# A change to a kernel

A Trainium2 kernel in Tile. Each change is traced through the code before it is run; then its result is given, and at the end why.

## The inputs

From the reference program:

~~~python
D_MODEL = 1024
BATCH = 1
SEQ = 512
DEPTH = 1
DEC_BATCH = 8
DEC_SEQ = 1
PAST_LEN = 256
PAGE_SIZE = 128
N_MEM = 256
SSM_WIDTH = D_MODEL // 2
SSM_GROUP = 16
SSM_GROUPS = SSM_WIDTH // SSM_GROUP
SSM_STATE = 64
ATT_HEAD_DIM = 64
ATT_HEADS_PER_GROUP = 4
DIL_PAIRS = ((128, 1), (512, 4), (2048, 16))
N_DIL = len(DIL_PAIRS)
ATT_HEADS = N_DIL * ATT_HEADS_PER_GROUP
ATT_WIDTH = ATT_HEADS * ATT_HEAD_DIM
ATT_OUT_WIDTH = ATT_HEADS_PER_GROUP * ATT_HEAD_DIM
MEM_HEADS = 4
MEM_HEAD_DIM = 128
MEM_WIDTH = MEM_HEADS * MEM_HEAD_DIM
N_BRANCH = 3
IN_WIDTH = SSM_WIDTH + 3 * ATT_WIDTH + MEM_WIDTH + N_BRANCH * D_MODEL
D_FF = 2816
CONV_W = 3
EPS = 1e-6
kernel_name = 'hybrid_s5_dilated_alibi_memxattn_convffn_step'
~~~

## The kernel

This version passes the check below. Parts that the changes do not touch are left out, as marked.

~~~python
import contextlib
import numpy as np
from concourse import bass, mybir
F32 = mybir.dt.float32
F32R = mybir.dt.float32r
I32 = mybir.dt.int32
AF = mybir.ActivationFunctionType
OP = mybir.AluOpType
AX = mybir.AxisListType
PSUM = bass.MemoryType.PSUM
DRAM = bass.MemoryType.DRAM
P = 128
D = 1024
KB = 8
SEQ = 512
NS = 8
NT = SEQ + NS
HN = NT // 2
C0 = 512 - HN
NMEM = 256
DFF = 2816
FB = DFF // P
EPS = 1e-6
NEG = -1e30
MSC = 128.0 ** -0.5
MAGIC = 12582912.0
RSQ = 1597463007.0
EARLY = 4
DK = ((0, 8), (8, 15), (15, 22))
DEBUG = False
PRIO = 600
WARM = 10
LOWP = 800
def build(nc, tc, I, O):
    V, A, G, T, S = nc.vector, nc.scalar, nc.gpsimd, nc.tensor, nc.sync
    prio = [0]
    def urgent():
        return tc.high_priority(offset=prio[0]) if prio[0] else contextlib.nullcontext()
    def f32(ap):
        return ap.bitcast(F32)
    def pool(name, bufs=1, **kw):
        cm = tc.tile_pool(name=name, bufs=bufs, **kw)
        return cm, cm.__enter__()
    def close(cm):
        cm.__exit__(None, None, None)
    def tt(e, o, a, b, op):
        e.tensor_tensor(o, a, b, op)
    def stt(o, a, s, b, op0, op1):
        V.scalar_tensor_tensor(o, a, s, b, op0, op1)
    base = []
    def keep(*a, **kw):
        cm, p = pool(*a, **kw)
        base.append(cm)
        return p
    cp = keep("const")
# ... lines 56 to 59 left out
    def ps_small(name):
        return pss.tile([P, 512], F32, tag="s", name=name)
    def ps_dense(name):
        return psd.tile([P, 1024], F32, tag="d", name=name)
    ones = cp.tile([P, P], F32, name="ones")
    V.memset(ones, 1.0)
    warm = cp.tile([P, 1], F32, name="warm")
    A.copy(warm, ones[:, 0:1])
    gv = cp.tile([P, 4, KB], F32, name="gv")
    S.dma_start(gv, I["gv"])
    ident = cp.tile([P, P], F32, name="ident")
    rstd = cp.tile([P, NT], F32, name="rstd")
    def weights():
        for f in range(4):
            yield f"mk{f}", I["wmk"][f]
        for c in range(4):
            yield f"mv{c}", I["wmv"][c]
        for i in range(26):
            yield f"in{i}", I["wi"][i]
        def ssm(d):
            yield f"in{26 + d}", I["wi"][26 + d]
            yield f"glu{d}", I["wglu"][d]
# ... lines 82 to 101 left out
    def wload():
        try:
            name, src = next(wsrc)
        except StopIteration:
            return
        n = src.shape[-1]
        raw = wp.tile([P, 1024], F32, tag="wr", name=f"wr_{name}")
        cuts = (0, n // 2, n) if name == "mk0" else (0, n)
        hi = wp.tile([P, 1024], F32R, tag="wh", name=f"wh_{name}")
        lo = wp.tile([P, 1024], F32R, tag="wl", name=f"wl_{name}")
        for a, b in zip(cuts, cuts[1:]):
            S.dma_start(raw[:, a:b], src[:, a:b])
        with urgent():
            for a, b in zip(cuts, cuts[1:]):
                A.copy(hi[:, a:b], raw[:, a:b])
                tt(V, lo[:, a:b], raw[:, a:b], f32(hi[:, a:b]), OP.subtract)
        wfly.append((name, hi, lo))
    def wget(name):
        if not wfly:
            wload()
        n, hi, lo = wfly.pop(0)
        assert n == name, (n, name)
        return hi, lo
    def wahead(n):
        while len(wfly) < n:
            k = len(wfly)
            wload()
            if len(wfly) == k:
                return
    HALVES = ((C0, 512, 0, HN), (512, 512 + HN, HN, NT))
    def dense(ps, w, k0, acts, first=True, last=True, halves=HALVES):
        hi, lo = w
        nk = len(acts)
        for i, (ah, al) in enumerate(acts):
            wh = hi[:, (k0 + i) * P:(k0 + i + 1) * P]
            wl = lo[:, (k0 + i) * P:(k0 + i + 1) * P]
            st = first and i == 0
            en = last and i == nk - 1
            for a, b, t0, t1 in halves:
                T.matmul(ps[:, a:b], lhsT=wh, rhs=ah[:, t0:t1], start=st, stop=False)
                T.matmul(ps[:, a:b], lhsT=wh, rhs=al[:, t0:t1], start=False, stop=False)
            for a, b, t0, t1 in halves:
                T.matmul(ps[:, a:b], lhsT=wl, rhs=ah[:, t0:t1], start=False, stop=en)
            side.pe(0.334 * len(halves))
        return ps
    ALL = slice(C0, C0 + NT)
    PR = slice(C0, C0 + SEQ)
    SM = slice(C0 + SEQ, C0 + NT)
    def split(hi, lo, src, g):
        A.activation(hi, src, AF.Identity, scale=g)
        stt(lo, src, g, f32(hi), OP.mult, OP.subtract)
    def tok_blocks(n):
        return [min(b * P, n - P) for b in range(-(-n // P))]
    def rms_stat(*a):
        with urgent():
            return rms_stat_(*a)
    def rms_bcast(*a):
        with urgent():
            return rms_bcast_(*a)
    def rms_stat_(pt, accs, n, name, pl):
        offs = tok_blocks(n)
        nb = len(offs)
        for i, acc in enumerate(accs):
            for b, o in enumerate(offs):
                T.matmul(pt[:, b:b + 1], lhsT=acc[:, o:o + P], rhs=ones[:, 0:1], start=(i == 0 and b == 0),
                         stop=(i == len(accs) - 1), skip_group_check=True)
        ms_ = pl.tile([P, nb], F32, name=f"{name}_ms")
        V.tensor_scalar(ms_, pt[:, :nb], 1.0 / D, EPS, OP.mult, OP.add)
        ri = pl.tile([P, nb], I32, name=f"{name}_ri")
        V.tensor_scalar(ri, ms_.bitcast(I32), -0.5, RSQ, OP.mult, OP.add)
        rt = ri.bitcast(F32)
        rq = pl.tile([P, nb], F32, name=f"{name}_rq")
        for _ in range(3):
            tt(V, rq, rt, rt, OP.mult)
            stt(rq, rq, -0.5, ms_, OP.mult, OP.mult)
            stt(rt, rq, 1.5, rt, OP.add, OP.mult)
        return rt
    def rms_bcast_(pbs, rt, n, out, name, pl):
        for b, o in enumerate(tok_blocks(n)):
            s = b * P
            e = min(n, s + P)
            dg = pl.tile([P, P], F32, tag=f"{name}_dg{b % 2}", name=f"{name}_dg{b}")
            V.tensor_scalar(dg, ident, rt[:, b:b + 1], None, OP.mult)
            pb = pbs[s // 512]
            c = s % 512
            T.matmul(pb[:, c:c + e - s], lhsT=ones, rhs=dg[:, s - o:e - o], start=True, stop=True)
        for i, pb in enumerate(pbs):
            w = min(512, n - 512 * i)
            V.tensor_copy(out[:, 512 * i:512 * i + w], pb[:, :w])
    class Side:
        def __init__(self):
            self.clock, self.tasks = 0.0, []
        def add(self, gen, delay=0.0):
            t = [self.clock + delay, gen]
            self.tasks.append(t)
            return t
        def pe(self, cost):
            end = self.clock + cost
            while self.tasks:
                t = min(self.tasks, key=lambda t: t[0])
                if t[0] > end:
# ... lines 203 to 212 left out
        def drain(self, what, tasks):
            t0 = self.clock
            while any(t in self.tasks for t in tasks):
                self.pe(1.0)
            if DEBUG:
                print(f"drain {what}: {self.clock - t0:.1f} at {self.clock:.1f}")
    side = Side()
    qk_cm, qkp = pool("qk", 1, side="right")
    qT = qkp.tile([P, 6, SEQ], F32, name="qT")
    kT = qkp.tile([P, 6, SEQ], F32, name="kT")
    m_cm, mp = pool("memkv", 1, side="right")
    qm = mp.tile([P, 4, SEQ], F32, name="qm")
    mkT = mp.tile([P, 4, NMEM], F32, name="mkT")
    mv = mp.tile([P, 2, 512], F32, name="mv")
    ms_cm, ms = pool("memstage", 1, side="right")
    memT = ms.tile([P, KB, NMEM], F32, name="memT")
    memh = ms.tile([P, KB, NMEM], F32R, name="memh")
    meml = ms.tile([P, KB, NMEM], F32R, name="meml")
    h_cm, hp = pool("h")
    xh = hp.tile([P, KB, NT], F32R, name="xh")
    xl = hp.tile([P, KB, NT], F32R, name="xl")
    z_cm, zp = pool("z")
    xt = zp.tile([P, KB, NT], F32, tag="zx", name="xt")
    qs = zp.tile([P, 6, NS], F32, name="qs")
    ks = zp.tile([P, 6, NS], F32, name="ks")
    vs = zp.tile([P, 2, 3, NS], F32, name="vs")
    qms = zp.tile([P, 4, NS], F32, name="qms")
    s5_cm, s5 = pool("s5")
    rc = s5.tile([P, 16, 64], F32, name="rc")
    rsn = s5.tile([P, 16, 64], F32, name="rsn")
    pwr = s5.tile([P, 9, 16], F32, name="pwr")
    pwi = s5.tile([P, 9, 16], F32, name="pwi")
    rwr = s5.tile([P, 8, 16], F32, name="rwr")
    rwi = s5.tile([P, 8, 16], F32, name="rwi")
    rho = s5.tile([P, 16], F32, name="rho")
    bbr = s5.tile([P, 16, 16], F32, name="bbr")
    bbi = s5.tile([P, 16, 16], F32, name="bbi")
    cri = s5.tile([P, 2, 16, 16], F32, name="cri")
    sdd = s5.tile([P, 4, 2, 16], F32, name="sdd")
    s0 = s5.tile([P, 2, 16, NS], F32, name="s0")
    sn = s5.tile([P, 2, 16, NS], F32, name="sn")
    pst = s5.tile([P, 2, 16], F32, name="pst")
    def s5_params():
        cm, q = pool("s5prm")
        cnt = [0]
        def tn(shape=(P, 16), dt=F32):
            cnt[0] += 1
            return q.tile(list(shape), dt, name=f"s5t{cnt[0]}")
        def ts(a, s1, op0, s2=None, op1=None):
            o = tn(a.shape)
            if op1 is None:
                V.tensor_scalar(o, a, s1, None, op0)
            else:
                V.tensor_scalar(o, a, s1, s2, op0, op1)
            return o
        def t2(a, b, op):
            o = tn(a.shape)
            tt(V, o, a, b, op)
            return o
        def t3(a, s, b, op0, op1):
            o = tn(a.shape)
            stt(o, a, s, b, op0, op1)
            return o
        def horner(x, cs):
            o = tn(x.shape)
            V.tensor_scalar(o, x, float(cs[0]), None, OP.mult)
            for c in cs[1:]:
                stt(o, o, float(c), x, OP.add, OP.mult)
            return o
        def rnd(x, c):
            t = ts(x, c, OP.mult, MAGIC, OP.add)
            return ts(t, MAGIC, OP.subtract)
        def exp(x):
            x = ts(x, -87.0, OP.max, 88.0, OP.min)
            n = rnd(x, 1.4426950408889634)
            r = t3(n, -0.693359375, x, OP.mult, OP.add)
            r = t3(n, 2.12194440e-4, r, OP.mult, OP.add)
            fact = [5040.0, 720.0, 120.0, 24.0, 6.0, 2.0, 1.0]
            p1 = horner(r, [1.0 / v for v in fact])
            e = tn(x.shape, I32)
            V.tensor_scalar(e, n, 127.0, 8388608.0, OP.add, OP.mult)
            return t3(p1, 1.0, e.bitcast(F32), OP.add, OP.mult)
        prm = tn((P, 3, 16))
        bri = tn((P, 2, 16, 16))
        with tc.high_priority(offset=LOWP):
            S.dma_start(prm, I["s5p"])
            S.dma_start(bri, I["s5c"][:, 2:4])
        are, aim = prm[:, 0], prm[:, 1]
        dt_ = exp(prm[:, 2])
        lam = tn((P, 32))
        tt(V, lam[:, 0:16], are, dt_, OP.mult)
        V.tensor_scalar(lam[:, 16:32], lam[:, 0:16], 8.0, None, OP.mult)
        mag = exp(lam)
        V.tensor_copy(rho, mag[:, 16:32])
        mag = mag[:, 0:16]
        th = tn((P, 112))
        tt(V, th[:, 0:16], aim, dt_, OP.mult)
        for i in range(6):
# ... lines 311 to 321 left out
        ch = ts(horner(z, cc), 1.0, OP.add)
        sth = t3(sh, 2.0, ch, OP.mult, OP.mult)
        s2 = t2(sh, sh, OP.mult)
        cth = ts(s2, -2.0, OP.mult, 1.0, OP.add)
        V.memset(pwr[:, 0], 1.0)
        V.memset(pwi[:, 0], 0.0)
        tt(V, pwr[:, 1], mag, cth[:, 0:16], OP.mult)
        tt(V, pwi[:, 1], mag, sth[:, 0:16], OP.mult)
        tmp = [tn((P, 4, 16)) for _ in range(2)]
        def cmul(e, orr, oi, ar, ai, br, bi, tm):
            tt(e, tm[0], ar, br, OP.mult)
            tt(e, tm[1], ai, bi, OP.mult)
            tt(e, orr, tm[0], tm[1], OP.subtract)
            tt(e, tm[0], ar, bi, OP.mult)
            tt(e, tm[1], ai, br, OP.mult)
            tt(e, oi, tm[0], tm[1], OP.add)
        for lo, m, by in ((1, 1, 1), (1, 2, 2), (1, 4, 4)):
            br = pwr[:, by:by + 1].broadcast_to([P, m, 16])
            bi = pwi[:, by:by + 1].broadcast_to([P, m, 16])
            cmul(V, pwr[:, by + 1:by + 1 + m], pwi[:, by + 1:by + 1 + m], pwr[:, lo:lo + m], pwi[:, lo:lo + m],
                 br, bi, [t[:, :m] for t in tmp])
        for i in range(8):
            G.tensor_copy(rwr[:, i], pwr[:, 7 - i])
            G.tensor_copy(rwi[:, i], pwi[:, 7 - i])
        am1 = ts(pwr[:, 1], -1.0, OP.add)
        den = t2(t2(are, are, OP.mult), t2(aim, aim, OP.mult), OP.add)
        rden = tn()
        V.reciprocal(rden, den)
        qr = t2(t2(t2(am1, are, OP.mult), t2(pwi[:, 1], aim, OP.mult), OP.add), rden, OP.mult)
        qi = t2(t2(t2(pwi[:, 1], are, OP.mult), t2(am1, aim, OP.mult), OP.subtract), rden, OP.mult)
        qrb = qr.unsqueeze(2).broadcast_to([P, 16, 16])
        qib = qi.unsqueeze(2).broadcast_to([P, 16, 16])
        ct = [tn((P, 16, 16)) for _ in range(2)]
        cmul(G, bbr, bbi, bri[:, 0], bri[:, 1], qrb, qib, ct)
        V.tensor_copy(rc[:, :, 0:1], cth[:, 16:32].unsqueeze(2))
        V.tensor_copy(rsn[:, :, 0:1], sth[:, 16:32].unsqueeze(2))
        btmp = [tn((P, 16, 32)) for _ in range(4)]
        for i in range(6):
            m = 2 ** i
            c0 = 16 * (i + 1)
            br = cth[:, c0:c0 + 16].unsqueeze(2).broadcast_to([P, 16, m])
            bi = sth[:, c0:c0 + 16].unsqueeze(2).broadcast_to([P, 16, m])
            a, b, c, d = (t[:, :, :m] for t in btmp)
            lr, li = rc[:, :, 0:m], rsn[:, :, 0:m]
            tt(G, a, lr, br, OP.mult)
            tt(G, b, li, bi, OP.mult)
            tt(G, rc[:, :, m:2 * m], a, b, OP.subtract)
            tt(V, c, lr, bi, OP.mult)
            tt(V, d, li, br, OP.mult)
            tt(V, rsn[:, :, m:2 * m], c, d, OP.add)
        close(cm)
    S.dma_start(memT[:, 0:2], I["memT"][:, 0:2])
    pw = ps_small("ps_warm")
    for _ in range(WARM):
        T.matmul(pw[:, 0:P], lhsT=ones, rhs=ones, start=True, stop=True)
    wload()
    for k in range(2, KB, 2):
# ... lines 379 to 385 left out
    macc = ms.tile([P, NMEM], F32, name="macc")
    msq = [ms.tile([P, NMEM], F32, name=f"msq{k}") for k in range(2)]
    xacc = ms.tile([P, NT], F32, name="xacc")
    def mem_squares():
        tt(G, macc, memT[:, 0], memT[:, 0], OP.mult)
        for k in range(1, KB):
            A.activation(msq[k % 2], memT[:, k], AF.Square)
            tt(G, macc, macc, msq[k % 2], OP.add)
    def x_part(k):
        S.dma_start(xt[:, k:k + 2], I["xT"][:, k:k + 2])
        for i in (k, k + 1):
            split(xh[:, i], xl[:, i], xt[:, i], gv[:, 0, i:i + 1])
            if i == 0:
                A.activation(xacc, xt[:, i], AF.Square)
            else:
                sq = ms.tile([P, NT], F32, tag=f"xsq{i % 2}", name=f"xsq{i}")
                A.activation(sq, xt[:, i], AF.Square)
                tt(G, xacc, xacc, sq, OP.add)
    pmk = []
    for f in range(4):
        w = wget(f"mk{f}")
        ps = ps_small(f"ps_mk{f}")
        for k in range(KB):
            wh = w[0][:, k * P:(k + 1) * P]
            wl = w[1][:, k * P:(k + 1) * P]
            T.matmul(ps[:, :NMEM], lhsT=wh, rhs=memh[:, k], start=(k == 0), stop=False)
            T.matmul(ps[:, :NMEM], lhsT=wh, rhs=meml[:, k], start=False, stop=False)
            T.matmul(ps[:, :NMEM], lhsT=wl, rhs=memh[:, k], start=False, stop=(k == KB - 1))
        pmk.append(ps)
        prio[0] = PRIO
        wahead(3)
        if f == 1:
            mem_squares()
        if f:
            x_part(2 * f - 2)
    pmv = ps_dense("ps_mv")
    pmr = ps_dense("ps_mr")
    mrs = ms.tile([P, NMEM], F32, name="mrs")
    mrt = None
    for c in range(4):
        w = wget(f"mv{c}")
        for kk in range(2):
            k = 2 * c + kk
            wh = w[0][:, kk * 512:(kk + 1) * 512]
            wl = w[1][:, kk * 512:(kk + 1) * 512]
            for b in range(2):
                bs = slice(b * P, (b + 1) * P)
                o = pmv[:, b * 512:(b + 1) * 512]
                T.matmul(o, lhsT=memh[:, k, bs], rhs=wh, start=(k == 0), stop=False)
                T.matmul(o, lhsT=memh[:, k, bs], rhs=wl, start=False, stop=False)
                T.matmul(o, lhsT=meml[:, k, bs], rhs=wh, start=False, stop=(k == KB - 1))
            side.pe(1.3)
        wahead(3)
        if c == 0:
# ... lines 440 to 443 left out
        if c == 0:
            mrt = rms_stat(pmr, [macc], NMEM, "mr", ms)
        if c == 1:
            rms_bcast([pmr[:, 512:1024]], mrt, NMEM, mrs, "mr", ms)
            for f in range(4):
                tt(V, mkT[:, f], pmk[f][:, :NMEM], mrs, OP.mult)
            S.dma_start(O["mkT"], mkT)
    s5done = {"tab": 0, "bat": 0}
    tabs = {}
    fl = "p a b -> p (a b)"
    fl3 = "p a b c -> p (a b c)"
    def bt(shape, tag, fb, n=1):
        return b5.tile(shape, F32, tag=f"{tag}{fb % n}", name=f"{tag}_{fb}")
    def s5_tables():
        for fb in range(4):
            while s5done["bat"] < fb - 1:
                yield 0, 2
            pr = slice(4 * fb, 4 * fb + 4)
            n9 = [P, 4, 9, 16]
            n8 = [P, 4, 8, 16]
            e1, e2 = bt(n9, "e1", fb, 2), bt(n9, "e2", fb, 2)
            gr, gi = bt(n8, "gr", fb), bt(n8, "gi", fb)
            ta = bt(n9, "ta", fb)
            cr = cri[:, 0, pr].unsqueeze(2).broadcast_to(n9)
            ci = cri[:, 1, pr].unsqueeze(2).broadcast_to(n9)
            wr = pwr[:, :, pr].rearrange("p n q -> p q n").unsqueeze(3).broadcast_to(n9)
            wi = pwi[:, :, pr].rearrange("p n q -> p q n").unsqueeze(3).broadcast_to(n9)
            br = bbr[:, pr].unsqueeze(2).broadcast_to(n8)
            bi = bbi[:, pr].unsqueeze(2).broadcast_to(n8)
            vr = rwr[:, :, pr].rearrange("p n q -> p q n").unsqueeze(3).broadcast_to(n8)
            vi = rwi[:, :, pr].rearrange("p n q -> p q n").unsqueeze(3).broadcast_to(n8)
            tt(V, gr, br, vr, OP.mult)
            tt(G, ta[:, :, 0:8], bi, vi, OP.mult)
            tt(V, gr, gr, ta[:, :, 0:8], OP.subtract)
            tt(V, gi, br, vi, OP.mult)
            ta = bt(n9, "tb", fb)
            tt(G, ta[:, :, 0:8], bi, vr, OP.mult)
            tt(V, gi, gi, ta[:, :, 0:8], OP.add)
            ta = bt(n9, "ta", fb)
            tt(G, e1, cr, wr, OP.mult)
            tt(G, ta, ci, wi, OP.mult)
            tt(V, e1, e1, ta, OP.subtract)
            ta = bt(n9, "tb", fb)
            tt(G, e2, cr, wi, OP.mult)
            tt(G, ta, ci, wr, OP.mult)
            stt(e2.rearrange(fl3), e2.rearrange(fl3), -1.0, ta.rearrange(fl3), OP.mult, OP.subtract)
            bp = bt([P, 2, 4, 32], "bp", fb)
            G.memset(bp, 0.0)
            G.tensor_copy(bp[:, 0, :, 0:16], bbr[:, pr])
            G.tensor_copy(bp[:, 1, :, 0:16], bbi[:, pr])
            kt = bt([P, 2, 240], "kt", fb)
            G.memset(kt[:, :, 0:112], 0.0)
            yield 0, 8
            gt = []
            for j, g in enumerate((gr, gi)):
                pt = ps_small(f"ps_gt{fb}{j}")
                for q in range(4):
                    T.transpose(pt[:, q * P:(q + 1) * P], g[:, q].rearrange(fl), ident)
                o = bt([P, 512], f"gt{j}", fb, 2)
                A.copy(o, pt)
                gt.append(o)
            yield 0.9, 5
            pk = ps_small(f"ps_k{fb}")
            for h in range(2):
                for q in range(4):
                    g = 4 * h + q
                    lp, g2 = g // 2, g % 2
                    rows = slice(64 * g2, 64 * g2 + 64)
                    o = pk[32 * q:32 * q + 32, h * P:(h + 1) * P]
                    T.matmul(o, lhsT=bp[rows, 0, lp], rhs=e1[rows, lp, 0:8].rearrange(fl), start=True, stop=False)
                    T.matmul(o, lhsT=bp[rows, 1, lp], rhs=e2[rows, lp, 0:8].rearrange(fl), start=False, stop=True)
            pkv = pk[:, 0:2 * P].rearrange("p (h x) -> p h x", h=2)
            A.copy(kt[:, :, 128:240], pkv[:, :, 16:128])
            tt(V, kt[:, :, 112:128], pkv[:, :, 0:16], sdd[:, fb], OP.add)
            yield 1.2, 2
            dk = dr.tile([16, 8, 240], F32, name=f"dk{fb}")
            dkv = dk.rearrange("c (h q) x -> q c h x", q=4)
            for q in range(4):
                S.dma_start(dkv[q], kt[32 * q:32 * q + 16])
            tm = bt([P, 8, P], "tm", fb, 2)
            for i in range(8):
                S.dma_start(tm[16 * i:16 * i + 16], dk[:, :, 112 - 16 * i:240 - 16 * i])
            yield 0, 10
            tabs[fb] = e1, e2, gt, tm
            s5done["tab"] = fb + 1
    def s5_batches():
        for fb in range(4):
            while s5done["tab"] <= fb or len(du) <= fb:
                yield 0, 2
            pr = slice(4 * fb, 4 * fb + 4)
            e1, e2, gt, tm = tabs[fb]
            ug = bt([P, 8, 80], "ug", fb)
            S.dma_start(ug, du[fb].rearrange("i (c g) x -> (i c) (g x)", g=8))
            yield 0, 4
            pvv = [ps_small(f"ps_v{fb}{j}") for j in range(2)]
            for lp in range(4):
                for j in range(2):
                    for g2 in range(2):
                        T.matmul(pvv[j][64 * g2:64 * g2 + 64, lp * 72:(lp + 1) * 72],
                                 lhsT=gt[j][:, lp * P + 64 * g2:lp * P + 64 * g2 + 64],
                                 rhs=ug[:, 2 * lp + g2, 8:80], start=True, stop=True)
            vr = bt([P, 4, 72], "vr", fb)
            vi = bt([P, 4, 72], "vi", fb)
            A.copy(vr.rearrange(fl), pvv[0][:, :288])
            A.copy(vi.rearrange(fl), pvv[1][:, :288])
            c_, s_ = rc[:, pr], rsn[:, pr]
            n64 = [P, 4, 64]
            tx = [bt(n64, f"tx{j}", fb) for j in range(4)]
            wr, wi = bt(n64, "wr", fb), bt(n64, "wi", fb)
            v0, v1 = vr[:, :, 0:64], vi[:, :, 0:64]
            tt(G, tx[0], v0, c_, OP.mult)
            tt(V, tx[1], v1, s_, OP.mult)
            tt(G, tx[2], v1, c_, OP.mult)
            tt(V, tx[3], v0, s_, OP.mult)
            tt(V, wr, tx[0], tx[1], OP.add)
            tt(V, wi, tx[2], tx[3], OP.subtract)
            rh = bt(n64, "rh", fb)
            V.tensor_copy(rh, rho[:, pr].unsqueeze(2).broadcast_to(n64))
            V.memset(rh[:, :, 0:1], 0.0)
            sr_, si_ = bt(n64, "sr", fb), bt(n64, "si", fb)
            V.tensor_tensor_scan(sr_.rearrange(fl), rh.rearrange(fl), wr.rearrange(fl), 0.0, OP.mult, OP.add)
            V.tensor_tensor_scan(si_.rearrange(fl), rh.rearrange(fl), wi.rearrange(fl), 0.0, OP.mult, OP.add)
            fr, fi = bt([P, 4, 73], "fr", fb), bt([P, 4, 73], "fi", fb)
            G.tensor_copy(fr[:, :, 0:8], s0[:, 0, pr])
            G.tensor_copy(fi[:, :, 0:8], s0[:, 1, pr])
            V.memset(fr[:, :, 8:9], 0.0)
            V.memset(fi[:, :, 8:9], 0.0)
            ty = [bt(n64, f"tx{j}", fb) for j in range(4)]
            tt(G, ty[0], sr_, c_, OP.mult)
            tt(V, ty[1], si_, s_, OP.mult)
            tt(G, ty[2], sr_, s_, OP.mult)
            tt(V, ty[3], si_, c_, OP.mult)
            tt(V, fr[:, :, 9:73], ty[0], ty[1], OP.subtract)
            tt(V, fi[:, :, 9:73], ty[2], ty[3], OP.add)
            G.tensor_copy(pst[:, 0, pr].unsqueeze(2), fr[:, :, 72:73])
            G.tensor_copy(pst[:, 1, pr].unsqueeze(2), fi[:, :, 72:73])
            n8 = [P, 4, NS]
            ar = pwr[:, 1, pr].unsqueeze(2).broadcast_to(n8)
            ai = pwi[:, 1, pr].unsqueeze(2).broadcast_to(n8)
            tz = [bt(n8, f"tz{j}", fb) for j in range(4)]
            tt(G, tz[0], ar, s0[:, 0, pr], OP.mult)
            tt(G, tz[1], ai, s0[:, 1, pr], OP.mult)
            tt(G, tz[2], ar, s0[:, 1, pr], OP.mult)
            tt(G, tz[3], ai, s0[:, 0, pr], OP.mult)
            tt(G, tz[0], tz[0], tz[1], OP.subtract)
            tt(G, tz[2], tz[2], tz[3], OP.add)
            tt(G, sn[:, 0, pr], vr[:, :, 64:72], tz[0], OP.add)
            tt(G, sn[:, 1, pr], vi[:, :, 64:72], tz[2], OP.add)
            yield 1.3, 12
            zg = bt([P, 8, 72], "zg", fb)
            for h in range(2):
                py = ps_small(f"ps_y{fb}{h}")
                rows = slice(64 * h, 64 * h + 64)
                for lp in range(4):
                    g = 2 * lp + h
                    o = py[:, lp * 72:(lp + 1) * 72]
                    T.matmul(o, lhsT=tm[:, g], rhs=ug[:, g, 0:72], start=True, stop=False)
                    T.matmul(o, lhsT=e1[rows, lp, 1:9].rearrange(fl), rhs=fr[rows, lp, 0:72], start=False, stop=False)
                    T.matmul(o, lhsT=e2[rows, lp, 1:9].rearrange(fl), rhs=fi[rows, lp, 0:72], start=False, stop=True)
                A.activation(zg.rearrange("p (l h) x -> p h l x", h=2)[:, h],
                             py[:, :288].rearrange("p (l x) -> p l x", l=4), AF.Gelu_apprx_tanh)
            s5done["bat"] = fb + 1
            s5t.append(side.add(s5_z(fb, zg), 5))
            yield 2.9, 0
    def s5_z(fb, zg):
        dz = dr.tile([8, P, 72], F32, name=f"dz{fb}")
        S.dma_start(dz.rearrange("i (c g) x -> (i c) (g x)", g=8), zg.rearrange(fl))
        zt = bt([P, 8, 72], "zt", fb)
        S.dma_start(zt, dz.rearrange("i p x -> p i x"))
        yield 0, 5
        hv = zh[:, fb, 0:512].rearrange("p (j i) -> p i j", i=8)
        lv = zl[:, fb, 0:512].rearrange("p (j i) -> p i j", i=8)
        A.copy(hv, zt[:, :, 8:72])
        tt(V, lv, zt[:, :, 8:72], f32(hv), OP.subtract)
        A.copy(zh[:, fb, 512:520], zt[:, 0, 0:8])
        tt(V, zl[:, fb, 512:520], zt[:, 0, 0:8], f32(zh[:, fb, 512:520]), OP.subtract)
    du = []
    xacts = [(xh[:, k], xl[:, k]) for k in range(KB)]
    def evac_u(fb, ps):
        with urgent():
            evac_u_(fb, ps)
    def evac_qk(*a):
        with urgent():
            evac_qk_(*a)
    def evac_u_(fb, ps):
        tt(V, ut[:, :, 8:72].rearrange("p i j -> p j i"), ps[:, PR].rearrange("p (j i) -> p j i", i=8),
           rstd[:, 0:512].rearrange("p (j i) -> p j i", i=8), OP.mult)
        tt(V, ut[:, 0, 0:8], ps[:, SM], rstd[:, 512:520], OP.mult)
        tt(V, ut[:, 7, 72:80], ps[:, SM], rstd[:, 512:520], OP.mult)
        d = dr.tile([8, P, 80], F32, name=f"du{fb}")
        S.dma_start(d.rearrange("i p x -> p i x"), ut)
        du.append(d)
    def dense_in(i, name):
        w = wget(f"in{i}")
        ps = dense(ps_dense(f"ps_{name}"), w, 0, xacts)
        wahead(3)
        return ps
    def evac_qk_(dst, smp, ps, ro):
        if ro:
            tt(V, dst.rearrange("p (r s) -> p s r", r=4), ps[:, PR].rearrange("p (s r) -> p s r", r=4),
               rstd[:, 0:512].rearrange("p (s r) -> p s r", r=4), OP.mult)
        else:
            tt(V, dst, ps[:, PR], rstd[:, 0:512], OP.mult)
        tt(V, smp, ps[:, SM], rstd[:, 512:520], OP.mult)
    with urgent():
        for b in range(2):
            V.tensor_scalar(mv[:, b], pmv[:, b * 512:(b + 1) * 512], mrt[:, b:b + 1], None, OP.mult)
    S.dma_start(O["mv"], mv)
    ptx = ps_small("ps_xr")
    xrt = rms_stat(ptx, [xacc], NT, "xr", ms)
    pu = dense_in(0, "u0")
    rms_bcast([ps_small("ps_xb0"), ps_small("ps_xb1")], xrt, NT, rstd, "xr", ms)
    close(ms_cm)
    zz = zp.tile([P, KB, NT], F32R, tag="zx", name="zz")
    zh, zl = zz[:, 0:4], zz[:, 4:8]
    ut_cm, utp = pool("ut", 1, side="right")
    ut = utp.tile([P, 8, 80], F32, name="ut")
    V.memset(ut, 0.0)
    b5 = None
    b5_cm = None
    s5t = []
    def s5_start():
        nonlocal b5, b5_cm
        b5_cm, b5 = pool("s5b")
        s5t.append(side.add(s5_tables()))
        s5t.append(side.add(s5_batches()))
        yield 0, 0
    s5t.append(side.add(s5_start()))
    for f in range(4):
        if f:
            pu = dense_in(f, f"u{f}")
        evac_u(f, pu)
    for j in range(4):
        evac_qk(qm[:, j], qms[:, j], dense_in(4 + j, f"qm{j}"), False)
    for f in range(6):
        evac_qk(kT[:, f], ks[:, f], dense_in(8 + f, f"k{f}"), f >= 2)
    S.dma_start(O["kT"], kT)
    S.dma_start(O["ksT"], ks)
    for f in range(6):
        evac_qk(qT[:, f], qs[:, f], dense_in(14 + f, f"q{f}"), f >= 2)
    side.drain("s5", s5t)
    S.dma_start(O["pst"], pst)
    S.dma_start(O["sst"], sn)
# ... lines 687 to 691 left out
    att = rp.tile([P, 2, NT], F32, name="att")
    omem = rp.tile([P, 4, NT], F32, name="omem")
    s2 = rp.tile([P, KB, NT], F32, name="s2")
    v_cm, vp = pool("v")
    vtok = vp.tile([P, 4, 768], F32, name="vtok")
    ma_cm, ma = pool("mematt", 2, side="right")
    def mem_prompt(j):
        pm = ma.tile([P, 4, NMEM], F32, tag="pm", name=f"pm{j}")
        mx, nm, dn, rd = (ma.tile([P, 4], F32, tag=f"m{x}", name=f"m{x}{j}") for x in ("mx", "nm", "dn", "rd"))
        for h in range(2):
            ps = ps_small(f"ps_ms{j}{h}")
            for b in range(2):
                T.matmul(ps[:, b * 256:(b + 1) * 256], lhsT=qm[:, j, (2 * h + b) * P:(2 * h + b + 1) * P],
                         rhs=mkT[:, j], start=True, stop=True)
            hs = slice(2 * h, 2 * h + 2)
            V.reduce_max(mx[:, hs], ps.rearrange("p (b m) -> p b m", b=2), axis=AX.X)
            V.tensor_scalar(nm[:, hs], mx[:, hs], -MSC, None, OP.mult)
            for b in range(2):
                c = 2 * h + b
                A.activation(pm[:, c], ps[:, b * 256:(b + 1) * 256], AF.Exp, bias=nm[:, c:c + 1], scale=MSC,
                             accum_out=dn[:, c:c + 1])
        V.reciprocal(rd, dn)
# ... lines 714 to 716 left out
        pt = ma.tile([P, 2, SEQ], F32, tag="pt", name=f"mpt{j}")
        for m in range(2):
# ... lines 719 to 721 left out
            if m:
                A.copy(pt[:, m], ps)
            else:
                V.tensor_copy(pt[:, m], ps)
        yield 0.9, 2
# ... lines 727 to 732 left out
    for f in range(6):
        ps = dense_in(20 + f, f"v{f}")
        vT = ev.tile([P, NT], F32, tag="e0", name=f"vT{f}")
        evac_qk(vT[:, 0:512], vs[:, f % 2, f // 2], ps, f >= 2)
        S.dma_start(O["vT"][:, f], vT[:, 0:512])
        def vtrans(f, vT):
            pt = ps_small(f"ps_vt{f}")
            for b in range(4):
                T.transpose(pt[:, b * P:(b + 1) * P], vT[:, b * P:(b + 1) * P], ident)
            A.copy(vtok[:, :, f * P:(f + 1) * P], pt.rearrange("p (b x) -> p b x", b=4))
            yield 0.5, 0
# ... lines 744 to 749 left out
    bias = at.tile([P, 4, 2, 256], F32, name="bias")
    S.dma_start(bias, I["bias"])
    sel = at.tile([P, 4, 32], F32, name="sel")
    S.dma_start(sel, I["sel"])
    bsel = at.tile([P, 4, P], F32, name="bsel")
    S.dma_start(bsel, I["bsel"])
    bm = at.tile([P, 4, 4, 2], F32, name="bm")
    S.dma_start(bm, I["bm"])
    def att_prompt(jp):
        md = at.tile([P, 2, 4, 2, 2], F32, tag="md", name=f"md{jp}")
        nm = at.tile([P, 2, 4, 2], F32, tag="nmx", name=f"nmx{jp}")
        pp = {}
        for b in range(4):
            for h in range(2):
# ... lines 764 to 776 left out
                for x in range(2):
                    c0 = 256 - nk if x == 0 else 0
                    p = at.tile([P, 256], F32, tag=f"p{h}{b}{x}", name=f"p{j}{b}{x}")
# ... lines 780 to 796 left out
        m1 = at.tile([P, 4, 2, 2], F32, tag="m1", name=f"m1{jp}")
        V.tensor_copy(m1.rearrange("p a b c -> p (a b c)"), pr_[:, 0:16])
        def tl(name):
            return at.tile([P, 4, 2], F32, tag=name, name=f"{name}{jp}")
# ... lines 801 to 815 left out
        fm = at.tile([P, 4, 4, 2], F32, tag="fm", name=f"fm{jp}")
# ... lines 817 to 830 left out
        for u in range(9):
            cur = None
            if u < 8:
# ... lines 834 to 838 left out
                st = at.tile([P, 512], F32, tag=f"pt{h}", name=f"pt{jp}{h}{b}")
# ... lines 840 to 862 left out
    def gate(i, d, tp=None):
        ps = dense_in(26 + 8 * i + d, f"g{i}{d}")
        t = ev.tile([P, NT], F32, tag="e0", name=f"gt{i}{d}")
        tt(V, t, ps[:, ALL], rstd, OP.mult)
        t1 = (tp or ev).tile([P, NT], F32, tag=f"t{i}{d % EARLY}" if tp else "t0", name=f"t{i}_{d}")
        A.activation(t1, t, AF.Tanh, scale=0.5)
        return t1
    def ssm_gated(d):
        t0 = gate(0, d)
        w = wget(f"glu{d}")
        pb = dense(ps_dense(f"ps_gb{d}"), w, 4, zacts)
        tb = ev.tile([P, NT], F32, tag="e1", name=f"tb{d}")
        A.activation(tb, pb[:, ALL], AF.Tanh, scale=0.5)
        pa = dense(ps_dense(f"ps_ga{d}"), w, 0, zacts)
        wahead(3)
        sg = ev.tile([P, NT], F32, tag="e0", name=f"sg{d}")
        stt(sg, tb, 1.0, pa[:, ALL], OP.add, OP.mult)
        stt(s2[:, d], t0, 1.0, sg, OP.add, OP.mult)
# ... lines 881 to 888 left out
    NC_ = 211
    KG = (129, 65, 17)
    CG = (0, 129, 194)
    SELF = (128, 129, 210)
    def att_sample():
        cm, q = pool("satt")
        kt = []
        for g in range(3):
            t = q.tile([P, 2, NS, KG[g]], F32, name=f"skt{g}")
            S.dma_start(t, I[f"skt{g}"])
            kt.append(t)
        va = q.tile([P, NS, 256], F32, name="sva")
        S.dma_start(va, I["sva"])
        vb = q.tile([80, NS, 256], F32, name="svb")
        S.dma_start(vb, I["svb"])
        sc = q.tile([P, 4, 256], F32, name="scst")
        S.dma_start(sc, I["scst"])
        sbias, qmask, nmask = sc[:, 0, 0:NC_], sc[:, 1].rearrange("p (n c) -> p n c", n=NS), sc[:, 2, 0:NS]
        qz = q.tile([P, 3, 2, NS, 32], F32, name="sqz")
# ... lines 908 to 923 left out
        p = q.tile([P, NC_], F32, name="sp")
        mx, nm, dn, rd = (q.tile([P, 1], F32, name=f"s_{x}") for x in ("mx", "nm", "dn", "rd"))
        V.tensor_tensor_reduce(p, ps[:, 0:NC_], sbias, 0.125, -3.0e38, OP.add, OP.max, mx)
        V.tensor_scalar(nm, mx, -1.0, None, OP.mult)
        A.activation(p, p, AF.Exp, bias=nm, accum_out=dn)
        V.reciprocal(rd, dn)
        V.tensor_scalar(p, p, rd, None, OP.mult)
        xs = q.tile([P, 3, NS], F32, name="sxs")
# ... lines 932 to 941 left out
        za = q.tile([P, 4, 4, 32], F32, name="sza")
        zb = q.tile([80, 4, 4, 32], F32, name="szb")
        ptx = q.tile([24, P], F32, name="sptx")
        vst = q.tile([24, 2, P], F32, name="svst")
# ... lines 946 to 962 left out
        so = q.tile([P, P], F32, name="sso")
# ... lines 964 to 974 left out
    def mem_sample():
        cm, q = pool("smem")
        qmk = q.tile([P, 256], F32, name="mqmask")
        S.dma_start(qmk, I["mqmask"])
        qz = q.tile([P, 4, NS, 32], F32, name="mqz")
# ... lines 980 to 983 left out
        for c in range(4):
            kc = q.tile([P, 2, 4, NMEM], F32, tag=f"mkc{c % 2}", name=f"mkc{c}")
# ... lines 986 to 992 left out
        for c in range(4):
# ... lines 994 to 999 left out
            if c < 2:
                kn = q.tile([P, 2, 4, NMEM], F32, tag=f"mkc{c % 2}", name=f"mkc{c + 2}")
# ... lines 1002 to 1005 left out
        for c in range(2):
            vc = q.tile([P, 2, 2, 512], F32, tag=f"mkc{c % 2}", name=f"mvc{c}")
            S.dma_start(vc, I["smv"][c])
            vcs.append(vc)
        p = q.tile([P, NMEM], F32, name="msp")
        mx, nm, dn, rd = (q.tile([P, 1], F32, name=f"sm_{x}") for x in ("mx", "nm", "dn", "rd"))
# ... lines 1012 to 1020 left out
        zz = q.tile([P, 2, 4, NS, 32], F32, name="mzz")
# ... lines 1022 to 1027 left out
        for c in range(4):
# ... lines 1029 to 1035 left out
            if c < 2:
                vn = q.tile([P, 2, 2, 512], F32, tag=f"mkc{c % 2}", name=f"mvc{c + 2}")
# ... lines 1038 to 1040 left out
        so = q.tile([P, P], F32, name="msso")
# ... lines 1042 to 1048 left out
    def samples():
        yield from att_sample()
        yield from mem_sample()
# ... lines 1052 to 1061 left out
    mh = mmp.tile([P, KB, NT], F32R, name="mh")
    ml = mmp.tile([P, KB, NT], F32R, name="ml")
    a2_cm, att2 = pool("attsplit")
    ah = att2.tile([P, 2, NT], F32R, name="ah")
    al = att2.tile([P, 2, NT], F32R, name="al")
    oh = att2.tile([P, 4, NT], F32R, name="oh")
    ol = att2.tile([P, 4, NT], F32R, name="ol")
    for hi, lo, src, n in ((ah, al, att, 2), (oh, ol, omem, 4)):
# ... lines 1070 to 1074 left out
    for d in range(KB):
# ... lines 1076 to 1079 left out
        a2 = ev.tile([P, NT], F32, tag="e0", name=f"a2{d}")
# ... lines 1081 to 1084 left out
        c2 = ev.tile([P, NT], F32, tag="e1", name=f"c2{d}")
# ... lines 1086 to 1096 left out
    x1 = xp.tile([P, KB, NT], F32, name="x1")
    hh = xp.tile([P, KB, NT], F32R, name="hh")
    hl = xp.tile([P, KB, NT], F32R, name="hl")
    rstd2 = rstd
    n_cm, np_ = pool("n2", 1, side="right")
    xacc2 = np_.tile([P, NT], F32, name="xacc2")
    macts = [(mh[:, k], ml[:, k]) for k in range(KB)]
    for d in range(KB):
        xr = np_.tile([P, NT], F32, tag=f"xr{d % 2}", name=f"xr{d}")
# ... lines 1106 to 1113 left out
        else:
            e = V if d == KB - 1 else G
            sq = np_.tile([P, NT], F32, tag="sq2", name=f"sq2{d}")
# ... lines 1117 to 1119 left out
    def dense_up(name):
        w = wget(name)
        ps = dense(ps_dense(f"ps_{name}"), w, 0, hacts)
        wahead(3)
        return ps
# ... lines 1125 to 1132 left out
    gh = [fp.tile([P, NT], F32R, name=f"gh{f}") for f in range(FB)]
    gl = [fp.tile([P, NT], F32R, name=f"gl{f}") for f in range(FB)]
    cw = fp.tile([P, 4, FB], F32, name="cw")
    S.dma_start(cw, I["cw"])
    st = fp.tile([P, FB, 2, NS], F32, name="st")
    S.dma_start(st, I["st"])
    co = fp.tile([P, FB, 18], F32, name="co")
    G.tensor_copy(co[:, :, 2:10], st[:, :, 1])
    for f in range(FB):
        ps = pa if f == 0 else dense_up(f"ua{f}")
        a = fp.tile([P, 2 + NT], F32, tag=f"a{f % 2}", name=f"a{f}")
# ... lines 1144 to 1147 left out
        c = ev.tile([P, NT], F32, tag="e0", name=f"c{f}")
# ... lines 1149 to 1154 left out
        ge = ev.tile([P, NT], F32, tag="e1", name=f"ge{f}")
        A.activation(ge, c, AF.Gelu_apprx_tanh, bias=cb)
        ps = pv if f == 0 else dense_up(f"uv{f}")
        gg = ev.tile([P, NT], F32, tag="t0", name=f"gg{f}")
# ... lines 1159 to 1163 left out
    def dense_dn(ps, d, halves):
        for c, (k0, k1) in enumerate(DK):
            dense(ps, wget(f"dn{d}{c}"), 0, [(gh[k], gl[k]) for k in range(k0, k1)], first=(c == 0), last=(c == 2),
                  halves=halves)
            wahead(3)
    facc = fp.tile([P, NT], F32, name="facc")
    for d in range(KB - 1):
        ps = ps_dense(f"ps_y{d}")
        dense_dn(ps, d, HALVES)
        t = ev.tile([P, NT], F32, tag="e0", name=f"yt{d}")
# ... lines 1174 to 1177 left out
        else:
            sq = ev.tile([P, NT], F32, tag="e1", name=f"fsq{d}")
# ... lines 1180 to 1186 left out
    rs3 = fp.tile([P, 2, HN], F32, name="rs3")
    def part(h, lo, hi):
        for c, i, k in kk[lo:hi]:
            dense(pys[h], ws[c], i, [(gh[k], gl[k])], first=(k == 0), last=(k == FB - 1), halves=HALVES[h:h + 1])
    def resid(h):
        a, b, t0, t1 = HALVES[h]
        t = ev.tile([P, HN], F32, tag="e0", name=f"yt{d}{h}")
        tt(V, t, pys[h][:, a:b], rstd2[:, t0:t1], OP.mult)
        tt(V, x1[:, d, t0:t1], x1[:, d, t0:t1], t, OP.add)
        sq = ev.tile([P, HN], F32, tag="e1", name=f"fsq{d}{h}")
        tt(V, sq, x1[:, d, t0:t1], x1[:, d, t0:t1], OP.mult)
        return sq
    def norm_out(h, rt):
        t0, t1 = HALVES[h][2:]
        rms_bcast([ps_small(f"ps_fb{h}")], rt, HN, rs3[:, h], f"fr{h}", fp)
        for e in range(KB - 1, -1, -1):
            o = x1[:, e, t0:t1]
            if e == KB - 1:
                stt(o, o, g3[:, e:e + 1], rs3[:, h], OP.mult, OP.mult)
            else:
                tt(G if e in (1, 3, 5) else V, o, o, rs3[:, h], OP.mult)
            if e % 2 == 0:
                S.dma_start(O["yT"][:, e:e + 2, t0:t1], x1[:, e:e + 2, t0:t1])
# ... lines 1210 to 1212 left out
    rt = rms_stat(ps_small("ps_f0"), [facc[:, 0:HN], sq], HN, "fr0", fp)
# ... lines 1214 to 1217 left out
    rt = rms_stat(ps_small("ps_f1"), [facc[:, HN:NT], sq], HN, "fr1", fp)
# ... lines 1219 to 1224 left out
_OUT = dict(yT=(P, KB, NT), mkT=(P, 4, NMEM), mv=(P, 2, 512), kT=(P, 6, SEQ), ksT=(P, 6, NS), vT=(P, 6, SEQ),
# ... lines 1226 to 1269 left out
def prep(i):
# ... lines 1271 to 1273 left out
    def fm(t):
        return c(t.T.reshape(-1, P, t.shape[0]).transpose(1, 0, 2))
    def wt(w):
        k, n = w.shape
        return c(w.reshape(k // P, P, n // P, P).transpose(2, 1, 0, 3).reshape(n // P, P, k))
    def vec(v):
        return v.reshape(-1, P).T
    A = consts()
# ... lines 1282 to 1298 left out
    def gp(t):
        return t.reshape(16, 2, 64, *t.shape[2:]).transpose(1, 2, 0, *range(3, t.ndim + 1)).reshape(P, 16, *t.shape[2:])
# ... lines 1301 to 1351 left out
def kernel(**inputs):
# ... lines 1353 to 1357 left out
    I = {k: nc.dram_tensor(f"in_{k}", v.shape, mybir.dt.from_np(v.dtype), kind="ExternalInput").ap()
         for k, v in arrays.items()}
    O = {k: nc.dram_tensor(f"out_{k}", s, F32, kind="ExternalOutput").ap() for k, s in _OUT.items()}
# ... lines 1361 to 1365 left out
~~~

## The check

Each version is built for the chip and then run in the instruction-level simulator with its race detector on. The run must end, and the outputs must be finite and agree with the reference within bounds. A version can fail by a data race, a semaphore race, a deadlock, NaN or inf, wrong values, a read of memory that it has not written, or a refusal by the build. The simulator fills memory that was never written with NaN and refuses most reads of bytes that still belong to an earlier tile. Tile gives a tile its slot at its first write; tiles of one tag take their slots in the order in which the code first writes them, while other ready work may be reordered; a deadlock over slots is found when the kernel is built. The race detector takes semaphore waits and drains, with what follows from them, as order. Queue order serves between TensorE's matmuls and transposes, except in the row-tile case below; on another engine it does not order a compute instruction's write after an earlier compute instruction's read, whatever the distance. It also counts as data races, when nothing orders them, two engines on one PSUM bank and 32-partition quadrant, reads included; two matmuls from different row tiles of one tiling mode into one bank and quadrant; and two Pool instructions in which different Q7 cores both read or both write the same 16 partitions, the cores being counted from each operand's start partition. A wait on an engine's compute instruction covers its earlier compute instructions. Most reads of SBUF or PSUM bytes last written under another tensor's name are refused, padding included.

## Change 1, to the kernel above

~~~diff
--- before.py
+++ after.py
@@ -30,7 +30,9 @@
 DEBUG = False
 PRIO = 600
 WARM = 10
+POOLW = ("in1", "in2", "in3")
 LOWP = 800
+TD0, TD1, TD2, TD3, TD4 = 18, 8, 4, 9, 8
 def build(nc, tc, I, O):
     V, A, G, T, S = nc.vector, nc.scalar, nc.gpsimd, nc.tensor, nc.sync
     prio = [0]
@@ -106,7 +108,7 @@
             return
         n = src.shape[-1]
         raw = wp.tile([P, 1024], F32, tag="wr", name=f"wr_{name}")
-        cuts = (0, n // 2, n) if name == "mk0" else (0, n)
+        cuts = (0, n // 2, n) if name in ("mk0", "mk1") else (0, n)
         hi = wp.tile([P, 1024], F32R, tag="wh", name=f"wh_{name}")
         lo = wp.tile([P, 1024], F32R, tag="wl", name=f"wl_{name}")
         for a, b in zip(cuts, cuts[1:]):
@@ -114,7 +116,7 @@
         with urgent():
             for a, b in zip(cuts, cuts[1:]):
                 A.copy(hi[:, a:b], raw[:, a:b])
-                tt(V, lo[:, a:b], raw[:, a:b], f32(hi[:, a:b]), OP.subtract)
+                tt(G if name in POOLW else V, lo[:, a:b], raw[:, a:b], f32(hi[:, a:b]), OP.subtract)
         wfly.append((name, hi, lo))
     def wget(name):
         if not wfly:
@@ -252,6 +254,8 @@
     s0 = s5.tile([P, 2, 16, NS], F32, name="s0")
     sn = s5.tile([P, 2, 16, NS], F32, name="sn")
     pst = s5.tile([P, 2, 16], F32, name="pst")
+    rotc = s5.tile([P, 96], F32, name="rotc")
+    rots = s5.tile([P, 96], F32, name="rots")
     def s5_params():
         cm, q = pool("s5prm")
         cnt = [0]
@@ -341,8 +345,8 @@
             cmul(V, pwr[:, by + 1:by + 1 + m], pwi[:, by + 1:by + 1 + m], pwr[:, lo:lo + m], pwi[:, lo:lo + m],
                  br, bi, [t[:, :m] for t in tmp])
         for i in range(8):
-            G.tensor_copy(rwr[:, i], pwr[:, 7 - i])
-            G.tensor_copy(rwi[:, i], pwi[:, 7 - i])
+            A.copy(rwr[:, i], pwr[:, 7 - i])
+            A.copy(rwi[:, i], pwi[:, 7 - i])
         am1 = ts(pwr[:, 1], -1.0, OP.add)
         den = t2(t2(are, are, OP.mult), t2(aim, aim, OP.mult), OP.add)
         rden = tn()
@@ -353,22 +357,8 @@
         qib = qi.unsqueeze(2).broadcast_to([P, 16, 16])
         ct = [tn((P, 16, 16)) for _ in range(2)]
         cmul(G, bbr, bbi, bri[:, 0], bri[:, 1], qrb, qib, ct)
-        V.tensor_copy(rc[:, :, 0:1], cth[:, 16:32].unsqueeze(2))
-        V.tensor_copy(rsn[:, :, 0:1], sth[:, 16:32].unsqueeze(2))
-        btmp = [tn((P, 16, 32)) for _ in range(4)]
-        for i in range(6):
-            m = 2 ** i
-            c0 = 16 * (i + 1)
-            br = cth[:, c0:c0 + 16].unsqueeze(2).broadcast_to([P, 16, m])
-            bi = sth[:, c0:c0 + 16].unsqueeze(2).broadcast_to([P, 16, m])
-            a, b, c, d = (t[:, :, :m] for t in btmp)
-            lr, li = rc[:, :, 0:m], rsn[:, :, 0:m]
-            tt(G, a, lr, br, OP.mult)
-            tt(G, b, li, bi, OP.mult)
-            tt(G, rc[:, :, m:2 * m], a, b, OP.subtract)
-            tt(V, c, lr, bi, OP.mult)
-            tt(V, d, li, br, OP.mult)
-            tt(V, rsn[:, :, m:2 * m], c, d, OP.add)
+        V.tensor_copy(rotc, cth[:, 16:112])
+        V.tensor_copy(rots, sth[:, 16:112])
         close(cm)
     S.dma_start(memT[:, 0:2], I["memT"][:, 0:2])
     pw = ps_small("ps_warm")
@@ -407,9 +397,10 @@
         ps = ps_small(f"ps_mk{f}")
         for k in range(KB):
             wh = w[0][:, k * P:(k + 1) * P]
-            wl = w[1][:, k * P:(k + 1) * P]
             T.matmul(ps[:, :NMEM], lhsT=wh, rhs=memh[:, k], start=(k == 0), stop=False)
             T.matmul(ps[:, :NMEM], lhsT=wh, rhs=meml[:, k], start=False, stop=False)
+        for k in range(KB):
+            wl = w[1][:, k * P:(k + 1) * P]
             T.matmul(ps[:, :NMEM], lhsT=wl, rhs=memh[:, k], start=False, stop=(k == KB - 1))
         pmk.append(ps)
         prio[0] = PRIO
@@ -448,16 +439,34 @@
             for f in range(4):
                 tt(V, mkT[:, f], pmk[f][:, :NMEM], mrs, OP.mult)
             S.dma_start(O["mkT"], mkT)
-    s5done = {"tab": 0, "bat": 0}
+    s5done = {"bat": 0, "own": False}
     tabs = {}
     fl = "p a b -> p (a b)"
     fl3 = "p a b c -> p (a b c)"
     def bt(shape, tag, fb, n=1):
         return b5.tile(shape, F32, tag=f"{tag}{fb % n}", name=f"{tag}_{fb}")
-    def s5_tables():
-        for fb in range(4):
-            while s5done["bat"] < fb - 1:
-                yield 0, 2
+    def s5_rot():
+        V.tensor_copy(rc[:, :, 0:1], rotc[:, 0:16].unsqueeze(2))
+        V.tensor_copy(rsn[:, :, 0:1], rots[:, 0:16].unsqueeze(2))
+        for i in range(6):
+            m = 2 ** i
+            for g0, g1 in ((0, 16),) if i < 5 else ((0, 8), (8, 16)):
+                n = [P, g1 - g0, m]
+                br = rotc[:, 16 * i + g0:16 * i + g1].unsqueeze(2).broadcast_to(n)
+                bi = rots[:, 16 * i + g0:16 * i + g1].unsqueeze(2).broadcast_to(n)
+                a, b, c, d = (b5.tile(n, F32, tag=f"tx{j}0", name=f"rt{i}{g0}{j}") for j in range(4))
+                lr, li = rc[:, g0:g1, 0:m], rsn[:, g0:g1, 0:m]
+                tt(G, a, lr, br, OP.mult)
+                tt(G, b, li, bi, OP.mult)
+                tt(G, rc[:, g0:g1, m:2 * m], a, b, OP.subtract)
+                tt(V, c, lr, bi, OP.mult)
+                tt(V, d, li, br, OP.mult)
+                tt(V, rsn[:, g0:g1, m:2 * m], c, d, OP.add)
+    def s5_tables(f0):
+        for fb in (f0, f0 + 2):
+            while s5done["bat"] < fb - 1 or s5done["own"]:
+                yield 0, 1
+            s5done["own"] = True
             pr = slice(4 * fb, 4 * fb + 4)
             n9 = [P, 4, 9, 16]
             n8 = [P, 4, 8, 16]
@@ -491,9 +500,9 @@
             G.memset(bp, 0.0)
             G.tensor_copy(bp[:, 0, :, 0:16], bbr[:, pr])
             G.tensor_copy(bp[:, 1, :, 0:16], bbi[:, pr])
-            kt = bt([P, 2, 240], "kt", fb)
-            G.memset(kt[:, :, 0:112], 0.0)
-            yield 0, 8
+            if fb == 0:
+                s5_rot()
+            yield 0, TD0 if fb == 0 else TD1
             gt = []
             for j, g in enumerate((gr, gi)):
                 pt = ps_small(f"ps_gt{fb}{j}")
@@ -502,7 +511,9 @@
                 o = bt([P, 512], f"gt{j}", fb, 2)
                 A.copy(o, pt)
                 gt.append(o)
-            yield 0.9, 5
+            yield 0.9, TD2
+            kt = bt([P, 2, 240], "kt", fb)
+            G.memset(kt[:, :, 0:112], 0.0)
             pk = ps_small(f"ps_k{fb}")
             for h in range(2):
                 for q in range(4):
@@ -515,7 +526,6 @@
             pkv = pk[:, 0:2 * P].rearrange("p (h x) -> p h x", h=2)
             A.copy(kt[:, :, 128:240], pkv[:, :, 16:128])
             tt(V, kt[:, :, 112:128], pkv[:, :, 0:16], sdd[:, fb], OP.add)
-            yield 1.2, 2
             dk = dr.tile([16, 8, 240], F32, name=f"dk{fb}")
             dkv = dk.rearrange("c (h q) x -> q c h x", q=4)
             for q in range(4):
@@ -523,13 +533,13 @@
             tm = bt([P, 8, P], "tm", fb, 2)
             for i in range(8):
                 S.dma_start(tm[16 * i:16 * i + 16], dk[:, :, 112 - 16 * i:240 - 16 * i])
-            yield 0, 10
+            s5done["own"] = False
+            yield 1.2, TD3
             tabs[fb] = e1, e2, gt, tm
-            s5done["tab"] = fb + 1
     def s5_batches():
         for fb in range(4):
-            while s5done["tab"] <= fb or len(du) <= fb:
-                yield 0, 2
+            while fb not in tabs or len(du) <= fb:
+                yield 0, 1
             pr = slice(4 * fb, 4 * fb + 4)
             e1, e2, gt, tm = tabs[fb]
             ug = bt([P, 8, 80], "ug", fb)
@@ -647,7 +657,7 @@
         tt(V, smp, ps[:, SM], rstd[:, 512:520], OP.mult)
     with urgent():
         for b in range(2):
-            V.tensor_scalar(mv[:, b], pmv[:, b * 512:(b + 1) * 512], mrt[:, b:b + 1], None, OP.mult)
+            A.activation(mv[:, b], pmv[:, b * 512:(b + 1) * 512], AF.Identity, scale=mrt[:, b:b + 1])
     S.dma_start(O["mv"], mv)
     ptx = ps_small("ps_xr")
     xrt = rms_stat(ptx, [xacc], NT, "xr", ms)
@@ -658,14 +668,15 @@
     zh, zl = zz[:, 0:4], zz[:, 4:8]
     ut_cm, utp = pool("ut", 1, side="right")
     ut = utp.tile([P, 8, 80], F32, name="ut")
-    V.memset(ut, 0.0)
+    G.memset(ut, 0.0)
     b5 = None
     b5_cm = None
     s5t = []
     def s5_start():
         nonlocal b5, b5_cm
         b5_cm, b5 = pool("s5b")
-        s5t.append(side.add(s5_tables()))
+        s5t.append(side.add(s5_tables(0)))
+        s5t.append(side.add(s5_tables(1), TD4))
         s5t.append(side.add(s5_batches()))
         yield 0, 0
     s5t.append(side.add(s5_start()))
~~~

### Trace

1. The diff, hunk by hunk.
   - Constants: `POOLW` and `TD0..TD4` = 18, 8, 4, 9, 8.
   - `wload`: mk1 is also cut at 512. The `lo` subtraction of in1, in2 and in3 moves to Pool (tags wr, wh, wl).
   - Pool s5 gains `rotc` and `rots`, [P, 96] each.
   - `s5_params`: the `rwr`/`rwi` copies go to ScalarE. The rotation doubling and its four temporaries `btmp` leave, and two copies into `rotc`/`rots` replace them.
   - mk matmuls: the `wl` products move to a second k loop.
   - New `s5_rot` in b5, tags tx00 to tx30. `s5_tables(f0)` becomes two generators with a flag `own`. `kt` is made later, the yield before the DMAs is dropped and its cost 1.2 goes to the last one, and `tabs` replaces the counter `tab`.
   - `mv` is scaled by ScalarE, `ut` is zeroed by Pool, and `s5_start` adds both generators.

2. mk1 cuts. `n` is 1024, so the ranges are 0:512 and 512:1024. The same ranges serve the DMA, the copy and the subtraction, so every byte of raw, hi and lo is written once. Closed.

3. Pool subtraction. Operands are `raw` (F32, SBUF), `f32(hi)` (F32, SBUF) and `lo` (F32R, SBUF). All start at partition 0 and none is in PSUM, the memory that the Trainium skill's PSUM page bars to GpSimd. The elementwise path computes in fp32, and the destination keeps the F32R name and dtype that the matmul reads. Does Pool accept an F32R output? The Trainium skill does not say; the operation is an ordinary 4-byte elementwise one, and this stays a small remainder of risk. Can the move cause a slot cycle? The wl tile is still first written after its own DMA and copy, and its readers are the same matmuls. No dependence on a later wl tile is added.

4. `rotc`/`rots`. `th` is (P, 112), and the old code sliced `cth` and `sth` up to 16*6+16 = 112, so `cth[:, 16:112]` is 96 wide and fits. Both copies are made before `close(cm)`, so the source still holds. The call of `s5_params` is in left-out lines, but the old `rc` came from the same call.

5. Indices of `s5_rot`. Old factor for i: `cth[:, 16*(i+1):16*(i+1)+16]`. New: `rotc[:, 16*i+g0:16*i+g1]`, which is cth at 16+16i+g0.
   - i=0, m=1: rotc 0:16, that is cth 16:32. It writes rc column 1 from column 0, the same as before.
   - i=3, m=8: rotc 48:64, that is cth 64:80. It writes columns 8:16.
   - i=5, m=32: groups 0:8 use rotc 80:88 and groups 8:16 use 88:96. Each writes columns 32:64 of its own groups from columns 0:32 of the same groups.
   All 64 columns of all 16 groups are filled. The column-0 copies use rotc 0:16, the old cth 16:32.

6. Tags and sizes of the temporaries. `bt(n64, f"tx{j}", fb)` gives the tag `tx{j}0`, and `s5_rot` names the same. For i=4 a tile holds 16*16 = 256 floats; for i=5 it holds 8*32 = 256; n64 holds 4*64 = 256. The slot does not grow. Can the single slot cycle? Tile `a` of one trip is read last by the subtraction into rc, traced before the next trip's first write of `a`. The same holds for b, c and d. The batches' tx tiles come later, since `fb not in tabs` keeps batch 0 back. Closed.

7. Is rc read before it is written? Its reader is `c_, s_ = rc[:, pr], rsn[:, pr]` in the batches. Batch 0 needs `tabs[0]`, set after table 0 has passed `if fb == 0: s5_rot()`. Pool writes rc, VectorE writes rsn, and each reads the other's tensors for the doubling. These are tile accesses that get their semaphores from the traced dependences.

8. ScalarE copies into `rwr`, `rwi`. The loop takes i from 0 to 7 and source 7-i; pwr rows 0..7 are written by then (0 and 1 directly, 2, 3:5 and 5:9 by the three cmul calls). SBUF to SBUF is legal. The reader on VectorE and Pool comes later in trace.

9. mk matmuls. The first loop opens with `start=(k == 0)` and issues 16 products; the second adds 8, with stop at k=7. Only the first matmul starts the group, so no written bit is cleared mid-sum. The PSUM page of the Trainium skill says a matmul without first_mm adds where the bit is set, and the 24 terms are the same set. `wl` is assigned inside the loop that uses it.

10. The two table generators. Can both be inside the shared tags gr, gi, ta, tb, bp, kt at once? `own` is tested and set with no yield between, and released only after the twelve DMAs are traced. Hand run:
    - Table 0 sets own, issues its elementwise work and the rotation, yields 18; then transposes, yields 4; then kt, pk, DMAs, own False, yields 9.
    - Table 1 wakes at delay 8, polls on own at delay 1, and starts after that release. Its condition `bat < 0` is false.
    - Table 0 resumes, stores tabs[0], and waits for fb=2 on `bat < 1`.
    - Batch 0 runs and sets bat to 1; table 2 may start, and table 3 needs bat 2.
    If table 3 enters before table 2, does anything stick? It releases own by itself without asking for batch 2, after which table 2 proceeds. No cycle.

11. Two-slot tags e1, e2, gt, tm go by fb % 2. Table 2 reuses the slots of fb 0 only with bat ≥ 1, and `s5done["bat"] = fb + 1` follows the last e1, e2 and tm reads of batch 0. Table 3 likewise needs bat 2, after batch 1. A tile is therefore never first written in trace before its predecessor's last read.

12. `kt` after the second yield: memset 0:112, ScalarE 128:240, VectorE 112:128. The whole 240 is covered before `S.dma_start(dkv[q], ...)`. kt of fb 1 first appears after kt of fb 0 has been read by its four DMAs. The PSUM tiles pt, pk, pvv and py are each evacuated before the next yield, so interleaving leaves no bank held.

13. Are tables handed over late? `tabs[fb]` is stored on resumption after delay 9. The generator then has either a further block or its end; the drain loop keeps calling `side.pe(1.0)` until each listed task leaves, and `s5t` holds both generators. `tab` has no remaining printed user. `side.add(s5_tables(1), TD4)` fits `add(self, gen, delay=0.0)`.

14. `mv` on ScalarE: the input is one 512-column PSUM bank, the scale is `mrt[:, b:b+1]`, an F32 [P, 1] view, and the output is SBUF F32. `split` already calls Identity with such a scale. mrt has two columns (256 tokens), so b=0,1 is inside. Bias is left at zero.

15. `ut` memset by Pool: 640 floats in SBUF from partition 0. `evac_u_` overwrites parts on VectorE and the DMA reads the whole tile, all after it in trace. Pool instructions added here and in step 5 all start at partition 0, so the same Q7 core serves the same 16 partitions throughout.

16. Space. s5 grows by 2*384 = 768 bytes per partition; s5prm loses 4*2048 = 8192 bytes, so the parameter stage shrinks. In the b5 stage only the 768 bytes come on top. The buffer counts of the weight pool are left out, so the total cannot be formed. A refusal is possible only if less than 768 bytes was free.

17. Weighing. No certain fault was found. The riskiest new access is the shared single-slot set of the two table generators; `while s5done["bat"] < fb - 1 or s5done["own"]` followed at once by `s5done["own"] = True` closes it. What remains is the unseen space total and Pool's F32R output. The forecast is a pass.

Verdict before the run: it passes the check (chance of passing: 88 in 100).

### Result

The version passed the check.

## Why change 1 passed

A near version deadlocked:

~~~text
DeadlockException: Deadlock detected!
Tile bp_1_967 (needed by I-968, InstMemset from kernel.py::499) is waiting for a slot of tag 'bp0' of pool 's5b' (bufs=1); all of that tag's slots are held by bp_0_791.
Tile kt_1_971 (needed by I-972, InstMemset from kernel.py::503) is waiting for a slot of tag 'kt0' of pool 's5b' (bufs=1); all of that tag's slots are held by kt_0_795.
Tile e1_2_1592 (needed by I-1605, InstTensorTensor from kernel.py::49) is waiting for a slot of tag 'e10' of pool 's5b' (bufs=1); all of that tag's slots are held by e1_0_771.
[cut]
~~~

From that version to this one:

~~~diff
--- before.py
+++ after.py
@@ -440,5 +440,5 @@
                 tt(V, mkT[:, f], pmk[f][:, :NMEM], mrs, OP.mult)
             S.dma_start(O["mkT"], mkT)
-    s5done = {"bat": 0}
+    s5done = {"bat": 0, "own": False}
     tabs = {}
     fl = "p a b -> p (a b)"
@@ -465,6 +465,7 @@
     def s5_tables(f0):
         for fb in (f0, f0 + 2):
-            while s5done["bat"] < fb - 1:
+            while s5done["bat"] < fb - 1 or s5done["own"]:
                 yield 0, 1
+            s5done["own"] = True
             pr = slice(4 * fb, 4 * fb + 4)
             n9 = [P, 4, 9, 16]
@@ -500,6 +501,4 @@
             G.tensor_copy(bp[:, 0, :, 0:16], bbr[:, pr])
             G.tensor_copy(bp[:, 1, :, 0:16], bbi[:, pr])
-            kt = bt([P, 2, 240], "kt", fb)
-            G.memset(kt[:, :, 0:112], 0.0)
             if fb == 0:
                 s5_rot()
@@ -514,4 +513,6 @@
                 gt.append(o)
             yield 0.9, TD2
+            kt = bt([P, 2, 240], "kt", fb)
+            G.memset(kt[:, :, 0:112], 0.0)
             pk = ps_small(f"ps_k{fb}")
             for h in range(2):
@@ -526,5 +527,4 @@
             A.copy(kt[:, :, 128:240], pkv[:, :, 16:128])
             tt(V, kt[:, :, 112:128], pkv[:, :, 0:16], sdd[:, fb], OP.add)
-            yield 1.2, 2
             dk = dr.tile([16, 8, 240], F32, name=f"dk{fb}")
             dkv = dk.rearrange("c (h q) x -> q c h x", q=4)
@@ -534,5 +534,6 @@
             for i in range(8):
                 S.dma_start(tm[16 * i:16 * i + 16], dk[:, :, 112 - 16 * i:240 - 16 * i])
-            yield 0, TD3
+            s5done["own"] = False
+            yield 1.2, TD3
             tabs[fb] = e1, e2, gt, tm
     def s5_batches():
~~~

The risk lies in two `s5_tables` generators sharing one-slot tags: gr, gi, ta, tb, bp and kt carry no parity suffix beyond 0.

In the near version nothing held table 1 back. Its test `s5done["bat"] < fb - 1` is 0 < 0. With delays 18 and 8 (the diff between the two versions leaves these constants alone), table 1 could write bp_1 and kt_1 while table 0 was suspended, before the code had issued the matmuls that read bp_0 or the DMAs that read kt_0. The message shows this overlap: bp_1 waits for tag 'bp0', held by bp_0, and kt_1 waits for 'kt0', held by kt_0. e1_2 waiting on e1_0 is likely downstream. The text is cut and does not print the edge that closes the cycle.

The deciding rule comes from the message and the stated slot rule: a one-slot tag passes on only when its holder is released, and first writes follow code order. The passing version tests `or s5done["own"]`, sets the flag with no yield between, and clears it after the DMAs that read kt and fill tm are traced. bp_0 and kt_0 therefore have all their readers in the code before bp_1 and kt_1 appear. Making kt later, or dropping the middle yield, without the flag is not run. In the kernel before the change, a single generator gave the same order.

On a chip. No chip run of this version is shown, and a pass in the simulator leaves that open.

The trace in hindsight. The forecast was right. Step 10 decided it, with step 12 for kt; both recount correctly, including the twelve DMAs (4 + 8). Step 7 is false in "Pool writes rc, VectorE writes rsn": column 0 of rc is written by `V.tensor_copy`, and Pool writes columns 1 to 63. Step 11 is false in "Two-slot tags e1, e2, gt, tm": parity picks between separate one-slot tags (gt has such a pair for each j), and the message shows 'e10' with bufs=1. Its conclusion from `bat` stands. The pass settles, for build and simulator, the doubts of step 3 (Pool writing F32R) and step 16 (the 768 bytes fit). Steps 4 and 16 rested partly on left-out lines, and step 3 on an assumption about Pool.

To carry over. When one generator is split into two that share one-slot tags, check at every yield whether the other can first-write a tag whose current tile still has readers not yet issued by the code. Look for a flag taken without a yield and released only after the last such reader.
